# A change to a kernel

A Trainium2 kernel in Tile. Each change is traced through the code before it is run; then its result is given, and at the end why.

## The inputs

From the reference program:

~~~python
D_MODEL = 2048
BATCH = 1
SEQ = 512
DEPTH = 1
MEM_LEN = 256
ML_HEADS = 4
ML_QK = 256
ML_V = 512
ML_CHUNK = 64
CONV_W = 4
ML_QK_W = ML_HEADS * ML_QK
ML_V_W = ML_HEADS * ML_V
FOX_HEADS = 16
FOX_HD = 128
FOX_W = FOX_HEADS * FOX_HD
Q_BLOCK = 128
X_HEADS = 4
X_HD = D_MODEL // X_HEADS
PEER_HEADS = 8
N_KEYS = 128
N_EXPERTS = N_KEYS * N_KEYS
PEER_DK = 256
PEER_TOPK = 16
PEER_TOK_BLOCK = 128
LN_EPS = 1e-5
DN_ALPHA = (2 * DEPTH) ** 0.25
DN_BETA = (8 * DEPTH) ** -0.25
SPLIT_SIZES = (ML_QK_W, ML_QK_W, ML_V_W, ML_V_W, ML_HEADS, ML_HEADS,
               FOX_W, FOX_W, FOX_W, FOX_HEADS, D_MODEL, D_MODEL)
IN_PROJ_W = sum(SPLIT_SIZES)
kernel_name = 'hybrid_mlstm_fox_peer_deepnorm'
F32 = jnp.float32
_drawn_inputs = setup_inputs
def setup_inputs(seed: int = 0) -> dict:
    key = jax.random.key(seed)
    ks = jax.random.split(key, 24)
    nrm = lambda k, shape, s: jax.random.normal(k, shape, F32) * s
    dinv = D_MODEL ** -0.5
    gate_b = jnp.stack([nrm(ks[5], (DEPTH, ML_HEADS), 0.1),
                        jnp.linspace(3.0, 6.0, ML_HEADS)[None, :] + nrm(ks[6], (DEPTH, ML_HEADS), 0.1)], axis=1)
    return {
        'x': jax.random.normal(ks[0], (BATCH, SEQ, D_MODEL), F32),
        'mem': jax.random.normal(ks[1], (BATCH, MEM_LEN, D_MODEL), F32),
        'w_in': nrm(ks[2], (DEPTH, D_MODEL, IN_PROJ_W), dinv),
        'ml_conv_w': nrm(ks[3], (DEPTH, CONV_W, 2 * ML_QK_W), CONV_W ** -0.5),
        'ml_conv_b': nrm(ks[4], (DEPTH, 2 * ML_QK_W), 0.02),
        'ml_gate_b': gate_b,
        'ml_norm_w': 1.0 + nrm(ks[7], (DEPTH, ML_V_W), 0.02),
        'fox_f_b': jnp.linspace(1.0, 4.0, FOX_HEADS)[None, :] + nrm(ks[8], (DEPTH, FOX_HEADS), 0.1),
        'w_branch_ml': nrm(ks[9], (DEPTH, ML_V_W, D_MODEL), ML_V_W ** -0.5 * DN_BETA),
        'w_branch_fox': nrm(ks[10], (DEPTH, FOX_W, D_MODEL), FOX_W ** -0.5 * DN_BETA),
        'w_out': nrm(ks[11], (DEPTH, D_MODEL, D_MODEL), dinv * DN_BETA),
        'w_xq': nrm(ks[12], (DEPTH, D_MODEL, D_MODEL), dinv),
        'w_xkv': nrm(ks[13], (DEPTH, D_MODEL, 2 * D_MODEL), dinv),
        'w_xo': nrm(ks[14], (DEPTH, D_MODEL, D_MODEL), dinv * DN_BETA),
        'peer_wq': nrm(ks[15], (DEPTH, D_MODEL, PEER_HEADS * PEER_DK), dinv),
        'peer_sub_keys': nrm(ks[16], (DEPTH, PEER_HEADS, 2, N_KEYS, PEER_DK // 2), (PEER_DK // 2) ** -0.5),
        'peer_u': nrm(ks[17], (DEPTH, N_EXPERTS, D_MODEL), dinv),
        'peer_v': nrm(ks[18], (DEPTH, N_EXPERTS, D_MODEL), DN_BETA * PEER_HEADS ** -0.5),
        'ln_w': 1.0 + nrm(ks[19], (DEPTH, 3, D_MODEL), 0.02),
        'ln_b': nrm(ks[20], (DEPTH, 3, D_MODEL), 0.02),
    }
def setup_inputs(seed=0):
    import zlib
    import numpy as np
    out = dict(_drawn_inputs(seed))
    spreads = {}
    factors = {'ml_conv_b': 8.0, 'ml_norm_w': 8.0}
    for name, (base, spread) in spreads.items():
        noise = np.random.default_rng([zlib.crc32(name.encode()), seed]).standard_normal(out[name].shape)
        drawn = base * np.exp(spread * noise) if base else spread * noise
        out[name] = __import__('jax').numpy.asarray(drawn.astype(out[name].dtype))
    for name, factor in factors.items():
        out[name] = (out[name] * factor).astype(out[name].dtype)
    return out
~~~

## The kernel

This version passes the check below. Parts that the changes do not touch are left out, as marked.

~~~python
import math
from contextlib import ExitStack
import numpy as np
import concourse.bass as bass
import concourse.tile as tile
from concourse import mybir
from concourse.masks import make_identity
F32 = mybir.dt.float32
F32R = mybir.dt.float32r
BF16 = mybir.dt.bfloat16
I32 = mybir.dt.int32
U32 = mybir.dt.uint32
# ... lines 13 to 16 left out
DRAM = bass.MemoryType.DRAM
P = 128
S = 512
D = 2048
NK = D // P
MEM = 256
H = 256
HB = H // P
# ... lines 25 to 27 left out
X_H, X_D = 4, 512
PH, PKEYS, TOPK = 8, 128, 16
NEG = -1.0e30
ALPHA = 2.0 ** 0.25
EPS = 1e-5
QH, KH, VH, OH = 0, 1024, 2048, 4096
# ... lines 34 to 43 stand in the diff
    NC_ = PKEYS
    with ExitStack() as ctx:
        cp = ctx.enter_context(tc.tile_pool(name="const", bufs=1))
        dp = ctx.enter_context(tc.tile_pool(name="scratch", bufs=1, space=DRAM))
        ps = ctx.enter_context(tc.tile_pool(name="ps", bufs=1, space=PSUM))
        wp = ctx.enter_context(tc.tile_pool(name="w", bufs=1))
        cnt, turn = [0], [0]
        def nm(s):
            cnt[0] += 1
            return f"{s}_{cnt[0]}"
        def pool(name, side=None):
            return tc.tile_pool(name=name, bufs=1, reuse_waits="tile", side=side)
# ... lines 56 to 62 left out
        def pair(pool, tag, bufs, n=512):
            h = pool.tile([P, n], F32R, tag=tag, bufs=bufs, name=nm(tag + "h"))
            l = pool.tile([P, n], F32R, tag=tag, bufs=bufs, name=nm(tag + "l"))
            return h, l
        def parts(a, b, n):
            return [(a[:, i:i + n], b[:, i:i + n]) for i in range(0, 512, n)]
        def drain(g):
            for _ in g:
                pass
        def mix(a, b, n):
            live = True
            for i, _ in enumerate(a):
                if live and i % n == n - 1:
                    live = next(b, 0) is None
# ... lines 77 to 101 left out
        def const_in(name, shape):
            t = cp.tile(shape, F32, tag=name, name="c_" + name)
            nc.gpsimd.dma_start(t, I[name])
            return t
        gbias = const_in("gate_b", [68, 1])
        convw = const_in("conv_w", [P, 16, 4])
        convb = const_in("conv_b", [P, 16])
        normw = const_in("norm_w", [P, 16])
        lnwT = const_in("ln_wT", [P, 3, 16])
        lnbT = const_in("ln_bT", [P, 3, 16])
        cols = cp.tile([P, 2, TB, 4], F32, tag="cols", name="cols")
# ... lines 113 to 126 stand in the diff
        def split_w(raw, i, cost, hold=None):
            ring["n"] += 1
            p = ring["pools"][ring["n"] % len(ring["pools"])]
            hi = p.tile([P, 1024], F32R, tag="whi", bufs=2, name=nm("whi"))
            lo = p.tile([P, 1024], F32R, tag="wlo", bufs=2, name=nm("wlo"))
            src = raw[:, i * 1024:(i + 1) * 1024]
            c = nc.scalar.copy(hi, src)
            if hold is not None:
                after(c, hold)
            s = nc.vector.tensor_sub(lo, src, hi.bitcast(F32))
            for f in ticks:
                f(s, cost)
# ... lines 139 to 141 left out
        def group_ws(src, X, nb, evac):
            src = aps(src)
            n = nb * P
            per = 2 if nb == 2 else 1
            banks = [mm_bank() for _ in range(4 // per)]
            last = 4 * len(src) - 1
            first = {}
            def mm(s, w, x, start=False, stop=False):
                o = banks[s // per][:, (s % per) * n:(s % per + 1) * n]
                i = nc.tensor.matmul(o, w, x, start=start and s % per == 0, stop=stop and s % per == per - 1)
                if s not in first:
                    first[s] = i
                    if s % per:
                        after(i, first[s - 1])
            for kt, ap in enumerate(src):
                raw = load_raw(ap)
                for half in range(2):
                    wh, wl = split_w(raw, half, nb)
                    for kk in range(2):
                        k = 4 * kt + 2 * half + kk
                        xh, xl = X[k]
                        for s in range(4):
                            c = slice(kk * 512 + s * P, kk * 512 + (s + 1) * P)
                            mm(s, wh[:, c], xh, start=k == 0)
                            mm(s, wh[:, c], xl)
                    for kk in range(2):
                        k = 4 * kt + 2 * half + kk
                        xh, xl = X[k]
                        for s in range(4):
                            c = slice(kk * 512 + s * P, kk * 512 + (s + 1) * P)
                            mm(s, wl[:, c], xh, stop=k == last)
                if kt < len(src) - 1:
                    yield
            for b in range(4 // per):
                evac(b, banks[b][:, :per * n])
            yield
        def group_as(src, X, nb, evac):
            src = aps(src)
            banks = [mm_bank() for _ in range(nb)]
            last = 4 * len(src) - 1
            for kt, ap in enumerate(src):
                raw = load_raw(ap)
                for half in range(2):
                    wh, wl = split_w(raw, half, nb)
                    for kk in range(2):
                        k = 4 * kt + 2 * half + kk
                        xh, xl = X[k]
# ... lines 189 to 193 left out
                    for kk in range(2):
                        k = 4 * kt + 2 * half + kk
                        xh, xl = X[k]
# ... lines 197 to 200 left out
                if kt < len(src) - 1:
                    yield
            for t in range(nb):
                evac(t, banks[t])
            yield
# ... lines 206 to 210 left out
        def rstd(o, var, t):
            v, w = t
            nc.vector.tensor_scalar(v, var, EPS, None, op0=ALU.add)
            nc.scalar.activation(w, v, AF.Sqrt)
            nc.vector.reciprocal(w, w)
            nc.vector.tensor_mul(v, v, w)
            nc.vector.tensor_mul(v, v, w)
            nc.vector.tensor_scalar(v, v, -0.5, 1.5, op0=ALU.mult, op1=ALU.add)
            nc.vector.tensor_mul(o, v, w)
# ... lines 220 to 225 stand in the diff
        fxv = dp.tile([4, P, 512], F32, tag="fxv", name="fxv")
        Ad = dp.tile([2, 4, P, 4, 2, MEM], F32, tag="Ad", name="Ad")
        Bd = dp.tile([4, 2, P, 4, 512], F32, tag="Bd", name="Bd")
        x2d = dp.tile([TB, P, 4, 512], F32, tag="x2d", name="x2d")
        gd = dp.tile([P, H // 64, NC_, 64], F32, tag="gd", name="gd")
        gad = dp.tile([NC_ // 2, P, 2 * H], F32, tag="gad", name="gad")
        wi = I["w_in"]
        r0s = ExitStack()
        r0 = r0s.enter_context(pool("r0"))
        def pr0():
            return pair(r0, "Z", 24)
        X0 = []
        def gates_stage(gp):
            gw = gp.tile([P, 16, 68], F32, tag="graw", name="gw")
            nc.scalar.dma_start(gw, I["gate_w"])
            gwh = gp.tile([P, 16, 68], F32R, tag="gwh", name="gwh")
            gwl = gp.tile([P, 16, 68], F32R, tag="gwl", name="gwl")
            split(gwh, gwl, gw)
# ... lines 244 to 248 left out
            raw = load_raw(I["x0T"])
            for q in range(4):
                a, b = pr0()
                split(a, b, raw[:, q * 512:(q + 1) * 512])
                X0.extend(parts(a, b, P))
            for k in range(NK):
                gate_mm(pa[:68, 0:P], k, *X0[k])
            for i in range(4):
                raw = load_raw(I["x1T"][i], 1536)
                for q in range(4):
                    a, b = pair(gp, "gx", 4, 384)
                    split(a, b, raw[:, q * 384:(q + 1) * 384])
                    gate_mm(pa[:68, P:], 4 * i + q, a, b)
            def gt(n):
                return gp.tile([36, S], F32, tag=n, name="g_" + n)
            z, a, e, u, F, gi, M, m = (gt(n) for n in ("z", "a", "e", "u", "F", "gi", "M", "m"))
            nc.scalar.activation(z, pa[:36, :], AF.Identity, bias=gbias[0:36, 0:1])
            nc.scalar.activation(gi[32:36], pa[64:68, :], AF.Identity, bias=gbias[64:68, 0:1])
            nc.vector.scalar_tensor_tensor(a, z, -1.0, z, op0=ALU.mult, op1=ALU.max)
# ... lines 268 to 279 left out
            nc.vector.tensor_tensor_scan(M[s4], gi[s4], gi[s4], 0.0, op0=ALU.max, op1=ALU.max)
            nc.vector.tensor_add(m[s4], F[s4], M[s4])
            nc.scalar.activation(m[s4], m[s4], AF.Exp, scale=-1.0)
            nc.vector.tensor_scalar(M[s4], M[s4], -1.0, None, op0=ALU.mult)
            nc.vector.tensor_scalar(F, F, -1.0, None, op0=ALU.mult)
            nc.gpsimd.dma_start(sc_ml, M[s4])
# ... lines 286 to 315 left out
        def ml0(mp, hT, m0):
            def mt(tag, bufs, n=512):
                return mp.tile([P, n], F32, tag=tag, bufs=bufs, name=nm(tag))
# ... lines 319 to 371 left out
            for g in range(4):
                box = {}
                def ev_g(t, b, box=box):
                    box["g"] = r0.tile([P, 512], F32, tag="Z", bufs=24, name=nm("m0"))
                    nc.scalar.activation(box["g"], b, AF.Sigmoid)
# ... lines 377 to 381 left out
        def fx0(fp, yT, m0, G):
            def ft(tag, bufs, n=512):
                return fp.tile([P, n], F32, tag=tag, bufs=bufs, name=nm(tag))
            for qd in range(4):
# ... lines 386 to 401 left out
                yield from group_as(wi[16 + 3 * qd], X0, 1, ev_q)
                yield from group_as(wi[17 + 3 * qd], X0, 1, ev_k)
# ... lines 404 to 406 left out
                yield from group_as(wi[18 + 3 * qd], X0, 1, ev_v)
                bank = sm_bank()
                j = None
                for s in range(4):
                    sl = slice(s * P, (s + 1) * P)
                    i = nc.tensor.matmul(bank[:, sl], box["q"][:, sl], box["k"][:, sl], start=True, stop=False)
                    if j is not None:
# ... lines 414 to 420 left out
                nc.vector.tensor_reduce(out=st[:, 0:4], in_=pv, axis=AX.X, op=ALU.max, negate=True)
# ... lines 422 to 425 left out
                nc.vector.tensor_tensor(pv, pv, st[:, 8:12].unsqueeze(2).to_broadcast([P, 4, P]), op=ALU.mult)
# ... lines 427 to 432 left out
                a, l = pr0()
                split(a, l, bank)
                yT.extend(parts(a, l, P))
            sg = []
            def ev_g(t, b):
                sg.append(ft("sg", 4))
                nc.scalar.activation(sg[-1], b, AF.Sigmoid)
            for g in range(4):
                yield from group_as(wi[28 + g], X0, 1, ev_g)
            def ev_b(t, b):
                g = len(G) // 4
                nc.vector.tensor_mul(sg[g], sg[g], b)
                nc.vector.tensor_add(sg[g], sg[g], m0[g])
                bank = turn4(sg[g])
                a, l = pr0()
                split(a, l, bank)
                G.extend(parts(a, l, P))
            for g in range(4):
                yield from group_as(I["w_br_fx"][g], yT, 1, ev_b)
        def ml1(mp, X, hpool, hT):
# ... lines 453 to 458 stand in the diff
                    j = 8 * (s // 2) + 2 * h + s % 2
                    t = mt("pre", 3, n + 4)
                    nc.vector.tensor_copy(t[:, 1:4], tail[:, j])
                    nc.scalar.copy(t[:, 4:], b)
                    q = mt("qk", 6, n)
                    conv(q, t, j)
                    nc.scalar.activation(q, q, AF.Silu)
                    qk[s] = q
                vt, ot = {}, {}
                def ev_v(t, b, vt=vt):
                    vt[1 + t] = mt("v", 4)
                    nc.scalar.copy(vt[1 + t], b)
                def ev_o(t, b, ot=ot):
                    ot[t] = mt("o", 3)
                    nc.scalar.activation(ot[t], b, AF.Sigmoid)
                yield from group_ws(wi[3 * h], X, 3, ev_qk)
                yield from group_as(wi[3 * h + 1], X, 3, ev_v)
                kp, vt[0] = mt("kp", 1, 256), mt("vp", 1)
                nc.sync.dma_start(kp, mlk[h])
                nc.sync.dma_start(vt[0], mlv[h])
                nM = mt("nM", 1, n)
                nc.sync.dma_start(nM, sc_ml[h, P:].partition_broadcast(P))
                pts = []
                for sb in range(TB):
                    q0 = max(sb - 1, 0) * P
                    bank = sm_bank()
                    for c in range(2):
                        w = kp[:, c * P:(c + 1) * P] if sb == 0 else qk[2 + c][:, q0:q0 + P]
                        nc.tensor.matmul(bank[:, :n - q0], w, qk[c][:, q0:], start=c == 0, stop=c == 1)
                    p = mt("p", 4, n)
                    decay(p[:, :n - q0], bank[:, :n - q0], nM[:, q0:], sb, h, sb > 0)
                    pts.append((p, q0))
                yield from group_as(wi[3 * h + 2], X, 3, ev_o)
# ... lines 492 to 500 left out
                nc.vector.scalar_tensor_tensor(dn, dn, -1.0, dn, op0=ALU.mult, op1=ALU.max)
# ... lines 502 to 506 left out
                for c in range(4):
                    bank = sm_bank()
                    for t in range(3):
                        nc.tensor.transpose(bank[:, t * P:(t + 1) * P], ot[t][:, c * P:(c + 1) * P], ident)
                    j = h * 4 + c
                    a, b = hpool()
                    nc.scalar.activation(a, bank[:, :n], AF.Copy, scale=normw[:, j:j + 1])
                    nc.vector.scalar_tensor_tensor(b, bank[:, :n], normw[:, j:j + 1], a.bitcast(F32),
# ... lines 515 to 528 stand in the diff
            with pool("fxa", side="right") as fp:
                def ft(tag, bufs, n=512):
                    return fp.tile([P, n], F32, tag=tag, bufs=bufs, name=nm(tag))
                def fox_head(h, q, k, kp, vs, off):
                    nF = ft("nF", 2)
                    nc.sync.dma_start(nF, sc_fx[h].partition_broadcast(P))
                    pr = []
                    for t in range(3):
# ... lines 537 to 548 left out
                        nc.vector.tensor_scalar(st[:, 1:2], st[:, 0:1], -1.0, None, op0=ALU.mult)
                        nc.scalar.activation(p, p, AF.Exp, bias=st[:, 1:2], accum_out=st[:, 2:3])
                        nc.vector.reciprocal(st[:, 3:4], st[:, 2:3])
                        nc.vector.tensor_scalar(p, p, st[:, 3:4], None, op0=ALU.mult)
# ... lines 553 to 571 left out
                    split(a, l, bank[:, :n])
                    yT.append((a, l))
                for qd in range(4):
# ... lines 575 to 584 left out
                    yield from group_ws(wi[16 + 3 * qd], X, 3, ev_q)
                    yield from group_ws(wi[17 + 3 * qd], X, 3, ev_k)
# ... lines 587 to 589 left out
                    yield from group_as(wi[18 + 3 * qd], X, 3, ev_v)
                    for s in range(4):
                        fox_head(4 * qd + s, qs[s], ks[s], kp[:, s * P:(s + 1) * P], vs, s * FX_D)
            with pool("fxg", side="right") as fp:
                sgf = []
                def ev_g(s, b):
                    t = fp.tile([P, n], F32, tag="sg", bufs=16, name=nm("sg"))
                    nc.scalar.activation(t, b, AF.Sigmoid)
                    sgf.append(t)
# ... lines 599 to 611 left out
        class Ends:
# ... lines 613 to 615 left out
            def t(self, tag, bufs, n=512):
                return self.xp.tile([P, n], F32, tag=tag, bufs=bufs, name=nm(tag))
            def residual(self, X_, W, first):
                nb, r = self.nb, self.r
                self.sts = self.xp.tile([P, 2, 32], F32, tag="sts", bufs=3, name=nm("rst"))
                for g in range(4):
                    def ev(t, b, g=g):
                        if first:
                            xr = self.t("row", 2)
                            rows = slice((self.b0 + t) * P, (self.b0 + t + 1) * P)
                            self.ld.dma_start(xr, I["x"][rows, g * 512:(g + 1) * 512])
                            r[t][g] = self.rp.tile([P, 512], F32, tag="r", bufs=4 * nb, name=nm("r"))
                        else:
                            xr = r[t][g]
                        nc.vector.scalar_tensor_tensor(r[t][g], xr, ALPHA, b, op0=ALU.mult, op1=ALU.add)
                        nc.vector.bn_stats(self.sts[:, t, 6 * g:6 * g + 6], r[t][g])
                    yield from group_as(W[g], X_, nb, ev)
            def norm(self, i, o, alloc, dst):
# ... lines 634 to 678 left out
            def attend(self, X1, alloc, PT):
                nb = self.nb
                for hp in range(2):
                    got = {}
                    def ev(t, bank, got=got):
                        p = self.t("p", 2)
                        st = self.xp.tile([P, 6], F32, tag="xst", bufs=4, name=nm("xst"))
                        bv = bank.rearrange("p (h m) -> p h m", h=2)
                        nc.vector.tensor_reduce(out=st[:, 0:2], in_=bv, axis=AX.X, op=ALU.max, negate=True)
                        for h in range(2):
                            sl = slice(h * MEM, (h + 1) * MEM)
                            nc.scalar.activation(p[:, sl], bank[:, sl], AF.Exp, bias=st[:, h:h + 1],
                                                 accum_out=st[:, 2 + h:3 + h])
                        nc.vector.reciprocal(st[:, 4:6], st[:, 2:4])
                        for h in range(2):
                            sl = slice(h * MEM, (h + 1) * MEM)
                            if self.b0:
                                nc.scalar.activation(p[:, sl], p[:, sl], AF.Copy, scale=st[:, 4 + h:5 + h])
                            else:
                                nc.vector.tensor_scalar(p[:, sl], p[:, sl], st[:, 4 + h:5 + h], None, op0=ALU.mult)
                        got[t] = p
                    yield from group_as([Ad[hp, i].rearrange("p a b c -> p (a b c)") for i in range(4)], X1, nb, ev)
                    cpb, w = 4 // nb, nb * P
                    for b in range(nb):
                        bank = sm_bank()
                        for c in range(cpb):
                            s = cpb * b + c
                            for t in range(nb):
                                nc.tensor.transpose(bank[:, c * w + t * P:c * w + (t + 1) * P],
                                                    got[t][:, s * P:(s + 1) * P], ident)
                        a, l = alloc()
                        split(a, l, bank)
                        PT.extend(parts(a, l, w))
        Bv = [[Bd[g, i].rearrange("p a c -> p (a c)") for i in range(2)] for g in range(4)]
        def mem_stage(xp, MT):
            for h in range(X_H):
                KT = []
                def ev_k(b, bank, KT=KT):
                    a, l = pair(xp, "kv", 8)
                    nc.scalar.activation(a, bank, AF.Copy, scale=X_D ** -0.5)
                    nc.vector.scalar_tensor_tensor(l, bank, X_D ** -0.5, a.bitcast(F32),
                                                   op0=ALU.mult, op1=ALU.subtract)
                    KT.extend(parts(a, l, MEM))
                yield from group_ws(I["w_xkv"][h], MT, 2, ev_k)
                for g in range(4):
                    def ev_a(b, bank, g=g, h=h):
                        t = xp.tile([P, 512], F32, tag="mo", bufs=3, name=nm("mo"))
                        nc.scalar.copy(t, bank)
                        nc.gpsimd.dma_start(Ad[h // 2, g, :, 2 * b:2 * b + 2, h % 2],
                                            t.rearrange("p (s c) -> p s c", s=2))
                    yield from group_ws([I["w_xqT"][g, h]], KT, 2, ev_a)
            for h in range(X_H):
                VT = []
                def ev_v(b, bank, VT=VT):
                    a, l = pair(xp, "kv", 8)
                    split(a, l, bank)
                    VT.extend(parts(a, l, MEM))
                yield from group_ws(I["w_xkv"][4 + h], MT, 2, ev_v)
                for g in range(4):
                    def ev_b(m, bank, g=g, h=h):
                        t = xp.tile([P, 512], F32, tag="mo", bufs=3, name=nm("mo"))
                        nc.scalar.copy(t, bank)
                        j = 2 * h + m
                        nc.gpsimd.dma_start(Bd[g, j // 4, :, j % 4], t)
                    yield from group_as([I["w_xo"][g, h]], VT, 2, ev_b)
        class Choice:
            def __init__(self, pl, tp, nb):
# ... lines 746 to 748 left out
                self.gates = pl.tile([P, nb, P], F32, tag="g2", name=nm("sel_g"))
# ... lines 750 to 757 left out
            def select(self, t, h0, sc):
                sel = self.sel
                def w(tag, shape, dt=F32, bufs=2):
                    return self.tp.tile([P] + list(shape), dt, tag=tag, bufs=bufs, name=nm(tag))
# ... lines 762 to 769 left out
                full = [P, 2, 16, 16]
                nc.vector.tensor_tensor(cand, vv[:, :, 0].unsqueeze(3).to_broadcast(full),
                                        vv[:, :, 1].unsqueeze(2).to_broadcast(full), op=ALU.add)
# ... lines 773 to 780 left out
                it = iota[:, 0:16].unsqueeze(1).unsqueeze(1).to_broadcast(full)
                sl = slice(h0 * 16, h0 * 16 + 32)
                for q, n in ((0, "i0"), (1, "i1")):
                    eq = w("eq", [2, 16, 16], bufs=1)
                    nc.vector.tensor_tensor(eq, pf[:, q].unsqueeze(3).to_broadcast(full), it, op=ALU.is_equal)
                    nc.vector.tensor_mul(eq, eq, ii[:, :, q].unsqueeze(2).to_broadcast(full))
                    nc.vector.tensor_reduce(out=sel[n][t][:, sl].rearrange("p (h k) -> p h k", h=2), in_=eq,
                                            axis=AX.X, op=ALU.add)
                nc.vector.tensor_tensor(sel["g"][t][:, sl].rearrange("p (h k) -> p h k", h=2), b,
                                        b[:, :, 0:1].to_broadcast([P, 2, 16]), op=ALU.subtract)
            def soften(self):
                nb = self.nb
                e = self.gates.rearrange("p t (h k) -> p (t h) k", k=16)
                sm = self.tp.tile([P, 8 * nb], F32, tag="s", bufs=2, name=nm("s"))
                nc.scalar.activation(e, e, AF.Exp)
                nc.vector.tensor_reduce(out=sm, in_=e, axis=AX.X, op=ALU.add)
                nc.vector.reciprocal(sm, sm)
                nc.vector.tensor_tensor(e, e, sm.unsqueeze(2).to_broadcast([P, 8 * nb, 16]), op=ALU.mult)
            def run(self, X2, ld):
                tp, nb = self.tp, self.nb
                for g in range(4):
                    qT = {}
                    ks = tp.tile([P, 4, P], F32, tag="keysT", bufs=2, name=nm("keysT"))
                    ld.dma_start(ks, I["keysT"][:, 4 * g:4 * g + 4])
                    def ev_q(b, bank, qT=qT):
                        t = tp.tile([P, 512], F32, tag="qT", bufs=3, name=nm("qT"))
                        nc.scalar.copy(t, bank)
                        if nb == 1:
                            u = tp.tile([P, 512], F32, tag="qT", bufs=3, name=nm("qT"))
                            nc.scalar.copy(u, turn4(t))
                            t = u
                        qT[b] = t
                    if nb == 1:
                        yield from group_as(I["peer_wq"][g], X2, 1, ev_q)
                    else:
                        yield from group_ws(I["peer_wq"][g], X2, 2, ev_q)
                    for t in range(nb):
                        bank = sm_bank()
                        for j in range(4):
                            if nb == 1:
                                w = qT[0][:, j * P:(j + 1) * P]
                            else:
                                o = (j % 2) * H + t * P
                                w = qT[j // 2][:, o:o + P]
                            nc.tensor.matmul(bank[:, j * P:(j + 1) * P], w, ks[:, j], start=True, stop=True)
                        sc = tp.tile([P, 512], F32, tag="sc", bufs=2, name=nm("sc"))
                        yield "s", nc.scalar.copy(sc, bank)
                        self.select(t, 2 * g, sc)
                self.soften()
            def indices(self, t):
                ef = self.tp.tile([P, P], F32, tag="ef", bufs=1, name=nm("ef"))
                nc.vector.scalar_tensor_tensor(ef, self.sel["i0"][0], float(PKEYS), self.sel["i1"][0],
                                               op0=ALU.mult, op1=ALU.add)
# ... lines 834 to 840 stand in the diff
            gat["n"] = gat.get("n", 0) + 1
            if "more" in gat and gat["n"] % 3 == 0:
                return gat["more"].tile([P, D], F32, tag="rows", bufs=1, name=nm(n))
            return gat["pool"].tile([P, D], F32, tag="rows", bufs=2, name=nm(n))
        def gather(table, t, k, s):
            rows = rows_tile("rows")
            i = nc.gpsimd.indirect_dma_start(out=rows, out_offset=None, in_=I[table],
# ... lines 848 to 850 left out
        def start_tok(t):
            x2l = gat["pool"].tile([P, D], F32, tag="x2l", name=nm("x2l"))
            nc.sync.dma_start(x2l, x2d[t].rearrange("p g c -> p (g c)"))
            tok[t] = {"x2l": x2l, "dots": {}}
        def job_u(t, k, s):
# ... lines 856 to 858 left out
            def use(s2):
                dots = tok[t]["dots"]
                if k % GB == 0:
                    dots[k // GB] = gat["pool"].tile([P, 2 * GB], F32, tag="dots", bufs=4, name=nm("dots"))
                d = dots[k // GB]
                if k == 0:
                    tok[t]["acc"] = gat["pool"].tile([P, D], F32, tag="acc", name=nm("gacc"))
                    nc.scalar.mul(tok[t]["acc"], tok[t]["x2l"], ALPHA)
                i = nc.vector.scalar_tensor_tensor(rows, rows, 1.0, tok[t]["x2l"], op0=ALU.mult, op1=ALU.mult,
# ... lines 868 to 873 left out
        def job_v(t, k, s):
            rows = gather("peer_v", t, k, s)
            def use(s2):
                d = tok[t]["dots"][k // GB]
                acc = tok[t]["acc"]
                i = nc.vector.scalar_tensor_tensor(acc, rows, d[:, GB + k % GB:GB + k % GB + 1], acc,
                                                   op0=ALU.mult, op1=ALU.add)
# ... lines 881 to 887 left out
        def fin_tail(a, st, w, b):
            nc.vector.scalar_tensor_tensor(a, a, st[:, 24:25], w, op0=ALU.subtract, op1=ALU.mult)
            nc.vector.scalar_tensor_tensor(a, a, st[:, 26:27], b, op0=ALU.mult, op1=ALU.add)
        lw = []
        def fin_load():
            del lw[:]
            for n in ("ln_w", "ln_b"):
                t = rows_tile("lw")
                nc.sync.dma_start(t, I[n][2].partition_broadcast(P))
                lw.append(t)
        def fin_gathered(t):
            acc = tok[t]["acc"]
            st = gat["pool"].tile([P, 32], F32, tag="fst", bufs=2, name=nm("fst"))
# ... lines 901 to 908 left out
        def add_jobs(t):
            lag = GB + 4
            for k in range(NC_ + lag):
                if k < NC_:
                    jobs.append((job_u, t, k))
                if k >= lag:
                    jobs.append((job_v, t, k - lag))
        def tick(s, cost):
            n = state["n"] = state["n"] + 1
# ... lines 918 to 924 stand in the diff
                state["done"] += 1
                state["later"].append((n + state["lag"], f(t, k, s)))
# ... lines 927 to 932 stand in the diff
        hT, yT, m0, G0 = [], [], [], []
        def first_block():
            with pool("ml0") as mp:
                yield from ml0(mp, hT, m0)
            with pool("fx0") as fp:
                yield from fx0(fp, yT, m0, G0)
            e["xs"] = ExitStack()
# ... lines 940 to 968 stand in the diff
            return pair(ap_, "A", 32, 384)
        X = []
        for i in range(4):
            raw = load_raw(I["x1T"][i], 1536)
            for q in range(4):
                a, b = prA()
                split(a, b, raw[:, q * 384:(q + 1) * 384])
                X.append((a, b))
        def take(g, n):
            for _ in range(n):
                next(g, 0)
        bs = ExitStack()
        hp_ = []
        def prB():
            return pair(hp_[0], "B", 32, 384)
        hT, yT, G = [], [], []
# ... lines 985 to 1003 stand in the diff
        drain(fx1(X, prB, yT, prA, G))
        bs.close()
        ring["pools"].append(ctx.enter_context(pool("w2")))
        bb = ExitStack()
        bp = bb.enter_context(pool("bB"))
        def pr1():
            return pair(bp, "B", 16)
        xs = ExitStack()
        xp = xs.enter_context(pool("xa1"))
        rs = ExitStack()
        e1 = Ends(xp, 1, 1, nc.sync, nc.scalar, rs.enter_context(pool("xr1")))
        e2 = Ends(xp, 2, 2, nc.sync, nc.scalar)
        Gb = [(h[:, :P], l[:, :P]) for h, l in G]
        Gc = [(h[:, P:], l[:, P:]) for h, l in G]
        X1b, X1c, X2b, X2, PTb, PTc = [], [], [], [], [], []
        res = e2.residual(Gc, I["w_out"], True)
        mix(e1.residual(Gb, I["w_out"], True), res, 2)
        e1.norm(0, X1b, pr1, False)
        take(res, 4)
        mix(e1.attend(X1b, pr1, PTb), res, 2)
        drain(res)
        big.close()
        cs = ExitStack()
        cpl = cs.enter_context(pool("x1c", side="right"))
        e2.norm(0, X1c, lambda: pair(cpl, "X", 16), False)
        att = e2.attend(X1c, pr1, PTc)
        mix(e1.residual(PTb, Bv, False), att, 4)
        e1.norm(1, X2b, pr1, True)
        rs.close()
        take(att, 2)
        with pool("pick1") as pp:
            c = Choice(pp, pp, 1)
            mix(c.run(X2b, nc.sync), att, 5)
            c.indices(1)
        drain(att)
        cs.close()
        fpl = ctx.enter_context(pool("x2c", side="right"))
# ... lines 1041 to 1047 stand in the diff
        bb.close()
        gap = ctx.enter_context(pool("gap"))
        gas, at = {}, [0]
        ahead = [min(NC_, max(LOOK, c + 2 * GA - 2)) for c in range(NC_)]
        spilled = {a // 2 for c in range(NC_) for a in range(ahead[c - 1] if c else 0, ahead[c])
                   if a % 2 and a - c >= 2 * GA - 2}
        abank = [None]
        def next_a(hold=None):
# ... lines 1056 to 1059 left out
            bank = abank[0][:, (c % 2) * H:(c % 2 + 1) * H]
            raw = load_raw(I["uT"][c])
            for kt in range(2):
                uh, ul = split_w(raw, kt, 2.1, hold)
                for kk in range(8):
                    k = kt * 8 + kk
                    sl = slice(kk * P, (kk + 1) * P)
                    xh, xl = X2[k]
# ... lines 1068 to 1071 left out
                for kk in range(8):
                    k = kt * 8 + kk
                    sl = slice(kk * P, (kk + 1) * P)
                    i = nc.tensor.matmul(bank, ul[:, sl], X2[k][0], start=False, stop=k == 15)
            abank[1:] = [i]
            if c % 2:
                ga = gap.tile([P, 512], F32, tag="ga", bufs=GA, name=nm("ga"))
# ... lines 1079 to 1083 left out
        pre = ExitStack()
        pp = pre.enter_context(pool("pre", side="right"))
        with pool("topk", side="right") as tp:
            c = Choice(pp, tp, 2)
            for w in c.run(X2, nc.sync):
                if w:
# ... lines 1090 to 1096 stand in the diff
        gp = gs.enter_context(pool("gbuild", side="right"))
        selT = {n: gp.tile([P, H], F32, tag=n + "T", name=n + "T") for n in ("i0", "i1", "g")}
        for t in range(HB):
            bank = o_bank()
            tt = slice(t * P, (t + 1) * P)
            for j, n in enumerate(("i0", "i1", "g")):
                nc.tensor.transpose(bank[:, j * P:(j + 1) * P], sel[n][t], ident)
            for j, n in enumerate(("i0", "i1", "g")):
                nc.vector.tensor_copy(selT[n][:, tt], bank[:, j * P:(j + 1) * P])
            for half in range(2):
                stage = [gp.tile([P, 64, 64], F32, tag="stage", bufs=3, name=nm("stage")) for _ in range(2)]
                for q in range(16):
                    ta = t * P + half * 64 + q * 4
# ... lines 1110 to 1125 stand in the diff
                        nc.scalar.copy(stage[ch][:, :, q * 4:q * 4 + 4], bv[:, ch * 64:ch * 64 + 64])
                for ch in range(2):
                    nc.scalar.dma_start(gd[:, 2 * t + half, ch * 64:ch * 64 + 64], stage[ch])
        gs.close()
# ... lines 1130 to 1150 stand in the diff
        fst = {}
        def stage_o(c0, dh, fill):
            banks = [[o_bank() for g in range(2)] for t in range(HB)]
            for jj in range(J // 2):
                raw = load_raw(I["vD"][c0 // 2 + jj, dh])
                for j in range(2):
                    c = c0 + 2 * jj + j
                    vh, vl = split_w(raw, j, 2.0)
# ... lines 1159 to 1162 left out
                    a, b = hs[c]
# ... lines 1164 to 1169 left out
                    for t in range(HB):
                        tt = slice(t * P, (t + 1) * P)
                        for g in range(2):
                            gs_ = slice(g * 512, (g + 1) * 512)
                            nc.tensor.matmul(banks[t][g], a[:, tt], vl[:, gs_], start=False, stop=c == c0 + J - 1)
                    fill(dh * J + 2 * jj + j)
            last = c0 + J == NC_
            if last and dh == 0:
                if state["done"] < len(jobs):
                    raise RuntimeError(f"{len(jobs) - state['done']} jobs left")
            if last and dh:
                while state["later"]:
                    state["later"].pop(0)[1](state["s"])
                fin_load()
            for t in range(HB):
                for g in range(2):
                    o = acc[t][:, dh * 1024 + g * 512:dh * 1024 + (g + 1) * 512]
                    if c0 == 0:
                        nc.vector.scalar_tensor_tensor(o, o, ALPHA, banks[t][g], op0=ALU.mult, op1=ALU.add)
                    else:
                        nc.vector.tensor_add(o, o, banks[t][g])
                if last:
                    if t not in fst:
                        fst[t] = mn.tile([P, 32], F32, tag="fst", bufs=2, name=nm("fst"))
# ... lines 1194 to 1206 left out
        for c0 in range(0, NC_, J):
# ... lines 1208 to 1242 left out
    gb = np.zeros((68, 1), np.float32)
# ... lines 1244 to 1265 left out
def kernel(**inputs):
# ... lines 1267 to 1269 left out
    arrays, I = {}, {}
    for name, a in layout({n: np.asarray(v) for n, v in inputs.items()}).items():
        arrays["in_" + name] = a = np.ascontiguousarray(a)
        I[name] = nc.dram_tensor("in_" + name, a.shape, mybir.dt.from_np(a.dtype), kind="ExternalInput").ap()
# ... lines 1274 to 1278 left out
~~~

## The check

Each version is built for the chip and then run in the instruction-level simulator with its race detector on. The run must end, and the outputs must be finite and agree with the reference within bounds. A version can fail by a data race, a semaphore race, a deadlock, NaN or inf, wrong values, a read of memory that it has not written, or a refusal by the build. The simulator fills memory that was never written with NaN and refuses most reads of bytes that still belong to an earlier tile. Tile gives a tile its slot at its first write; tiles of one tag take their slots in the order in which the code first writes them, while other ready work may be reordered; a deadlock over slots is found when the kernel is built. The race detector takes semaphore waits and drains, with what follows from them, as order. Queue order serves between TensorE's matmuls and transposes, except in the row-tile case below; on another engine it does not order a compute instruction's write after an earlier compute instruction's read, whatever the distance. It also counts as data races, when nothing orders them, two engines on one PSUM bank and 32-partition quadrant, reads included; two matmuls from different row tiles of one tiling mode into one bank and quadrant; and two Pool instructions in which different Q7 cores both read or both write the same 16 partitions, the cores being counted from each operand's start partition. A wait on an engine's compute instruction covers its earlier compute instructions. Most reads of SBUF or PSUM bytes last written under another tensor's name are refused, padding included.

## Change 1, to the kernel above

~~~diff
--- before.py
+++ after.py
@@ -34,10 +34,10 @@
 MLI, MLF = 6144, 6148
 FQ, FK, FV, FF = 6152, 8200, 10248, 12296
 GML, GFX = 12312, 14360
-J = 8
+J = 16
 GB = 8
-LOOK = 44
-GA = 9
+LOOK = 60
+GA = 7
 MIX = 4
 def build(tc, I, out):
     nc = tc.nc
@@ -113,14 +113,17 @@
         ei = [cp.tile([P, P], I32, tag=f"ei{t}", name=f"ei{t}") for t in range(2)]
         gg = [cp.tile([P, P], F32, tag=f"gg{t}", name=f"gg{t}") for t in range(2)]
         ticks = []
-        raws = {"n": 0, "pools": [wp], "bufs": (2, 2)}
+        raws = {"n": 0, "pools": [wp]}
         def split(hi, lo, src):
             nc.scalar.copy(hi, src)
             return nc.vector.tensor_sub(lo, src, hi.bitcast(F32))
         def load_raw(src, n=2048):
             raws["n"] += 1
-            p = raws["pools"][raws["n"] % len(raws["pools"])]
-            raw = p.tile([P, 2048], F32, tag="raw", bufs=raws["bufs"][p is not wp], name=nm("raw"))
+            if jobs and state["done"] >= len(jobs) and "more" not in gat and raws["n"] % 2:
+                raw = rows_tile("raw")
+            else:
+                p = raws["pools"][raws["n"] % len(raws["pools"])]
+                raw = p.tile([P, 2048], F32, tag="raw", bufs=1 if p is raws.get("one") else 2, name=nm("raw"))
             nc.sync.dma_start(raw[:, :n], src)
             return raw
         ring = {"n": 0, "pools": [wp]}
@@ -220,6 +223,7 @@
         sc_ml = dp.tile([4, S], F32, tag="sc_ml", name="sc_ml")
         sc_fx = dp.tile([16, S], F32, tag="sc_fx", name="sc_fx")
         mg = dp.tile([16, P, 384], F32, tag="mg", name="mg")
+        sgd = dp.tile([16, P, 384], F32, tag="sgd", name="sgd")
         mlk = dp.tile([ML_H, P, 256], F32, tag="mlk", name="mlk")
         mlv = dp.tile([ML_H, P, 512], F32, tag="mlv", name="mlv")
         fxk = dp.tile([4, P, 512], F32, tag="fxk", name="fxk")
@@ -453,6 +457,12 @@
             n = 384
             def mt(tag, bufs, n=512):
                 return mp.tile([P, n], F32, tag=tag, bufs=bufs, name=nm(tag))
+            for g in range(4):
+                def ev_g(s, b, g=g):
+                    t = mt("qk", 6, n)
+                    nc.scalar.activation(t, b, AF.Sigmoid)
+                    nc.scalar.dma_start(sgd[g * 4 + s], t)
+                yield from group_ws(wi[12 + g], X, 3, ev_g)
             for h in range(ML_H):
                 qk = {}
                 def ev_qk(s, b, h=h, qk=qk):
@@ -515,14 +525,12 @@
                                                    op0=ALU.mult, op1=ALU.subtract)
                     hT.append((a, b))
             for g in range(4):
-                sg = {}
-                def ev_g(s, b, sg=sg):
-                    sg[s] = mt("qk", 6, n)
-                    nc.scalar.activation(sg[s], b, AF.Sigmoid)
+                sg = [mt("qk", 6, n) for _ in range(4)]
+                for q in range(4):
+                    nc.sync.dma_start(sg[q], sgd[g * 4 + q])
                 def ev_b(s, b, sg=sg, g=g):
                     nc.vector.tensor_mul(sg[s], sg[s], b)
                     nc.scalar.dma_start(mg[g * 4 + s], sg[s])
-                yield from group_ws(wi[12 + g], X, 3, ev_g)
                 yield from group_ws(I["w_br_ml"][g], hT, 3, ev_b)
         def fx1(X, ypool, yT, galloc, G):
             n = 384
@@ -834,7 +842,7 @@
                 nc.vector.tensor_copy(ei[t], ef)
                 nc.vector.tensor_copy(gg[t], self.sel["g"][0])
         jobs = []
-        state = {"done": 0, "credit": 0.0, "rate": 0.0, "later": [], "n": 0, "lag": 2}
+        state = {"done": 0, "credit": 0.0, "rate": 0.0, "later": [], "n": 0, "lag": 2, "mult": 1.0}
         gat = {}
         tok = {}
         def rows_tile(n):
@@ -918,7 +926,7 @@
             state["s"] = s
             while state["later"] and state["later"][0][0] <= n:
                 state["later"].pop(0)[1](s)
-            state["credit"] = min(state["credit"] + state["rate"] * cost, 2.0)
+            state["credit"] = min(state["credit"] + state["rate"] * cost * state["mult"], 2.0)
             while state["credit"] >= 1.0 and state["done"] < len(jobs):
                 state["credit"] -= 1.0
                 f, t, k = jobs[state["done"]]
@@ -927,6 +935,8 @@
         def set_rate(units):
             state["rate"] = (len(jobs) - state["done"]) / units
             state["credit"] = 0.0
+        ms_ = ExitStack()
+        mtp = ms_.enter_context(pool("memt", side="right"))
         wx = ExitStack()
         raws["pools"].append(wx.enter_context(pool("wx", side="right")))
         ring["pools"].append(raws["pools"][1])
@@ -940,29 +950,29 @@
             e["x"] = Ends(e["xs"].enter_context(pool("xa0")), 0, 1, nc.gpsimd, nc.gpsimd)
             yield from e["x"].residual(G0, I["w_out"], True)
         e = {}
-        with pool("memt", side="right") as tp:
-            MT = []
-            for i in range(2):
-                raw = load_raw(I["memT"][i])
-                for q in range(4):
-                    a, b = pair(tp, "M", 16)
-                    split(a, b, raw[:, q * 512:(q + 1) * 512])
-                    MT += parts(a, b, MEM)
-            with pool("mem", side="right") as xp:
-                ms = mem_stage(xp, MT)
-                for _ in range(3):
-                    next(ms)
-                with pool("gates", side="right") as gp:
-                    gates_stage(gp)
-                mix(first_block(), ms, MIX)
-                X1, X2, PT = [], [], []
-                e["x"].norm(0, X1, pr0, False)
-                for _ in range(4):
-                    next(ms, 0)
-                mix(e["x"].attend(X1, pr0, PT), ms, 1)
-                drain(ms)
+        MT = []
+        for i in range(2):
+            raw = load_raw(I["memT"][i])
+            for q in range(4):
+                a, b = pair(mtp, "M", 16)
+                split(a, b, raw[:, q * 512:(q + 1) * 512])
+                MT += parts(a, b, MEM)
+        with pool("mem", side="right") as xp:
+            ms = mem_stage(xp, MT)
+            for _ in range(3):
+                next(ms)
+            with pool("gates", side="right") as gp:
+                gates_stage(gp)
+            mix(first_block(), ms, MIX)
+            X1, X2, PT = [], [], []
+            e["x"].norm(0, X1, pr0, False)
+            for _ in range(4):
+                next(ms, 0)
+            mix(e["x"].attend(X1, pr0, PT), ms, 1)
+            drain(ms)
         wx.close()
         del raws["pools"][1:], ring["pools"][1:]
+        ms_.close()
         big = ExitStack()
         ap_ = big.enter_context(pool("bigA", side="right"))
         def prA():
@@ -985,19 +995,19 @@
         mls = ExitStack()
         ml = ml1(mls.enter_context(pool("ml1", side="right")), X, prB, hT)
         take(ml, 2)
-        drain(e["x"].residual(PT, Bv, False))
+        mix(e["x"].residual(PT, Bv, False), ml, 2)
         e["x"].norm(1, X2, pr0, True)
         e["xs"].close()
         take(ml, 2)
         with pool("pick0") as pp:
             c = Choice(pp, pp, 1)
-            mix(c.run(X2, nc.gpsimd), ml, 4)
+            mix(c.run(X2, nc.gpsimd), ml, 1)
             c.indices(0)
         r0s.close()
         gat["pool"] = ctx.enter_context(pool("gat"))
         hp_.append(bs.enter_context(pool("bigB")))
         add_jobs(0)
-        set_rate(900.0)
+        set_rate(800.0)
         ticks.append(tick)
         drain(ml)
         mls.close()
@@ -1041,7 +1051,8 @@
         while state["done"] < len(jobs):
             raise RuntimeError(f"{len(jobs) - state['done']} jobs left")
         add_jobs(1)
-        set_rate(1040.0)
+        set_rate(940.0)
+        state["mult"] = 0.5
         drain(e2.residual(PTc, Bv, False))
         e2.norm(1, X2, lambda: pair(fpl, "X", 16), True)
         xs.close()
@@ -1090,7 +1101,7 @@
                     for _ in range(3):
                         next_a(w[1])
         sel = c.sel
-        state["lag"] = 3
+        state["lag"], state["mult"] = 3, 1.0
         def o_bank():
             return mm_bank()
         gs = ExitStack()
@@ -1110,16 +1121,16 @@
                     bank = o_bank()
                     full = [P, 4, P]
                     it = iota.unsqueeze(1).to_broadcast(full)
-                    o1 = gp.tile(full, F32, tag="o1", bufs=2, name=nm("o1"))
+                    o1 = gp.tile(full, F32, tag="o1", bufs=3, name=nm("o1"))
                     nc.vector.tensor_tensor(o1, selT["i1"][:, ta:ta + 4].unsqueeze(2).to_broadcast(full), it,
                                             op=ALU.is_equal)
-                    o0 = gp.tile(full, F32, tag="o0", bufs=2, name=nm("o0"))
+                    o0 = gp.tile(full, F32, tag="o0", bufs=3, name=nm("o0"))
                     nc.vector.tensor_tensor(o0, selT["i0"][:, ta:ta + 4].unsqueeze(2).to_broadcast(full), it,
                                             op=ALU.is_equal)
                     for u in range(4):
                         hold = nc.scalar.activation(o0[:, u], o0[:, u], AF.Copy, scale=selT["g"][:, ta + u:ta + u + 1])
                         nc.tensor.matmul(bank[:, u * P:(u + 1) * P], o1[:, u], o0[:, u], start=True, stop=True)
-                    if q % 4 == 3:
+                    if q % 2:
                         next_a(hold)
                     bv = bank.rearrange("p (t c) -> p c t", t=4)
                     for ch in range(2):
@@ -1130,21 +1141,19 @@
         pre.close()
         mn = ctx.enter_context(pool("main"))
         gat["more"] = mn
-        raws["pools"] = [wp, mn]
+        raws["pools"], raws["one"] = [wp, mn, wp], mn
         acc = [mn.tile([P, D], F32, tag=f"acc{t}", name=f"acc{t}") for t in range(HB)]
-        hs, gates = {}, [None]
+        hs = {}
         def stage_h(c):
-            if c % 4 == 0:
-                gt = mn.tile([P, H // 64, 4, 64], F32, tag="G", bufs=2, name=nm("G"))
-                nc.sync.dma_start(gt, gd[:, :, c:c + 4])
-                gates[0] = gt
+            gt = mn.tile([P, H // 64, 2, 64], F32, tag="G", bufs=2, name=nm("G"))
+            nc.sync.dma_start(gt, gd[:, :, c:c + 2])
             if c // 2 in spilled:
                 ga = mn.tile([P, 512], F32, tag="gb", bufs=1, name=nm("gb"))
                 nc.sync.dma_start(ga, gad[c // 2])
             else:
                 ga = gas.pop(c // 2)
             gv = ga.rearrange("p (c b t) -> p c b t", c=2, t=64)
-            nc.vector.tensor_mul(gv, gv, gates[0][:, :, c % 4:c % 4 + 2].rearrange("p b c t -> p c b t"))
+            nc.vector.tensor_mul(gv, gv, gt.rearrange("p b c t -> p c b t"))
             a, b = pair(mn, "hp", J + 2)
             split(a, b, ga)
             hs[c], hs[c + 1] = parts(a, b, H)
~~~

### Trace

**Step 1: the diff, hunk by hunk.**
- Constants: `J` 8→16, `LOOK` 44→60, `GA` 9→7.
- `load_raw`: every odd load may use tag `rows` of `gat["pool"]`. Tag `raw` has 1 buffer in the pool `raws["one"]`.
- New DRAM tile `sgd` [16, P, 384].
- `ml1`: the gate groups `wi[12+g]` move to the front, through tag `qk` and `sgd`, and are read back in the branch loop.
- `mult` enters `state` and the credit.
- `memt` is opened before `wx` and closed after it.
- `ml` is interleaved with `residual` (2) and `c.run` (1). The rates become 800 and 940, with `mult` 0.5 and then 1.0.
- Gate build: `o0`/`o1` get 3 buffers, and `next_a` runs at every odd `q`.
- `stage_h`: one `G` tile per two chunks. `raws["pools"]` becomes `[wp, mn, wp]`.

**Step 2: names.** `load_raw` names `jobs`, `state`, `gat` and `rows_tile`, all defined further down. The first printed call is the `memT` loop, which follows those definitions. `state["mult"]` is in the dictionary before any tick. Every name resolves.

**Step 3: `sgd`.** For g = 0..3 and s = 0..3, `sgd[g * 4 + s]` is written with [P, 384]. The branch loop reads `sgd[g * 4 + q]`, so all 16 entries are written earlier in code under the same name. The DMAs use different queues, scalar and sync, and the Trainium skill says a queue orders nothing between DMAs. Both touch a pool tile, so Tile places the semaphore wait. For tag `qk`, with 6 buffers, the second trip's tiles 2 and 3 wait for `mg` stores of the first trip. Those depend on the first trip's matmuls and `sgd` loads, not on the second trip, so no cycle forms.

**Step 4: is `hp_[0]` read before it exists?** `prB` reads `hp_[0]`, filled after `pick0`. Advances of `ml` before that:
- `take(ml, 2)`: 2.
- `residual` with `Bv` of two pieces yields 4·2 = 8; every second one gives 4.
- `take`: 2.
- `c.run` yields 4·(4+1) = 20; each gives one, so 20.

The sum is 28. `ml1` uses 16 for the gates and 4+4+4 for head 0, also 28. Advance 28 stops at the last `yield` of the `ev_o` group, and `hpool()` is reached on advance 29. By then `hp_.append(...)` has run. It fits exactly.

**Step 5: pool stacks.** On the right: `memt`, `wx`, `mem`, `gates`. They close as gates, mem, `wx.close()`, `ms_.close()`: last in, first out. The same pools are live at the peak.

**Step 6: can a raw in the `rows` tag wait on itself?** A raw DMA may need the slot of a gathered tile whose `use(s2)` is issued in a later tick. If the hidden lines order that use after `s2`, and `s2` reads this raw, a cycle forms. The dangerous case is the last job issued in a second-half tick with its neighbour one tick before, followed by an odd load.
- Jobs: 128 + 128 = 256, rate 256/800 = 0.32, cost 3, so 0.96 per tick.
- Ticks left in `ml1` and `fx1`: 20 groups of 8 in `ml1`, less 56, gives 104. `fx1` gives 160 if its left-out part holds 8 groups. Together 264, with credit total 253.44 and 253 jobs issued.
- `e1.residual` then adds 0.32 four times: job 254 at tick 266, total 254.72 at tick 268. `res` adds 0.64: job 255 at tick 269, nominal total 256.00 at tick 270, a second half.

So rounding decides. In doubles 0.32·3 lands on the double just below 0.96 (a tie resolved to even), which is a multiple of 2^-52. The additions are then exact, and 264 of them fall about 42 units of 2^-52 short. The few 0.32 and 0.64 additions cannot make that up. Job 256 goes out at tick 271, a first half, after job 255's use has been popped (269+2). The next raw load follows tick 272 and finds that slot free. Job 256's use, at tick 273, holds the other slot. No cycle, provided the hidden group count is 8.

**Step 7: the `lw` tiles.** `fin_load` also takes two `rows` tiles. Whether block 0 calls it is in left-out lines; the printed call comes after `"more"` is set, where `load_raw` avoids `rows`.

**Step 8: are all jobs issued for block 1?** The requirement is 940 units. At `mult` 0.5: residual 32 and `c.run` 64 give 48, and 24 `next_a` calls at 4.2 give about 50. In the gate build, 2·2·8 = 32 calls give 134. The remaining 72 chunks give about 302. `stage_o` gives 512 − 32 = 480 by the check. The sum is about 1014 > 940, so the `RuntimeError` is not raised.

**Step 9: look-ahead.** Calls before main are 24+32 = 56, plus left-out initial ones, against `LOOK` = 60; the old figures were 40 and 44. `ahead[0]` = 60. Odd a ≥ 13 are spilled, leaving pairs 0..5 in 6 of 7 `ga` slots and one slot for spills. For c ≥ 49 the newest a is c+11, not spilled, again 6 pairs. The loop around `stage_h` is left out.

**Step 10: `hp` slots.** `pair` takes both tiles from one tag, so `J + 2` = 18 buffers are 9 pairs, or 18 chunks. One block of 16 and one pair ahead fit.

**Step 11: space.** Main: `hp` +8 tiles of 2 KiB = +16,384 B; `G` −4,096; `raw` in `mn` −8,192; `ga` −4,096. Net 0. Gate build: `o0` and `o1` +4,096, `ga` −4,096. Net 0.

**Step 12: `G` shapes.** `gd[:, :, c:c + 2]` is [P, 4, 2, 64], the tile's own shape. Rearranged to p c b t it is [P, 2, 4, 64], equal to `gv`. `tensor_mul` has both inputs in SBUF, spanning the same partitions.

**Step 13: weighing.** No fault is certain on the printed lines. The riskiest new access is the raw load in tag `rows`. It is closed by the due test `state["later"][0][0] <= n` with the tick count of step 6, though part of that rests on left-out groups. Deadlock is the runner-up. The forecast is that the version passes.

Verdict before the run: it passes the check (chance of passing: 75 in 100).

### Result

The version passed the check.

## Why change 1 passed

A near version deadlocked:

~~~text
DeadlockException: Deadlock detected!
Tile gb_5619_32846 (needed by I-32847, InstDMACopy from kernel.py::1154) is waiting for a slot of tag 'gb' of pool 'main' (bufs=1); all of that tag's slots are held by gb_5608_32795.
Tile hph_5525_32325 (needed by I-32327, InstTensorCopy from kernel.py::118) is waiting for a slot of tag 'hp' of pool 'main' (bufs=10); all of that tag's slots are held by hph_5482_32095, hph_5490_32141, hph_5500_32190, hph_5508_32235, hph_5517_32281, hpl_5483_32096, hpl_5491_32142, hpl_5501_32191, hpl_5509_32236, hpl_5518_32282.
[cut]
~~~

From that version to this one:

~~~diff
--- before.py
+++ after.py
@@ -38,5 +38,5 @@
 GB = 8
 LOOK = 60
-GA = 9
+GA = 7
 MIX = 4
 def build(tc, I, out):
@@ -114,5 +114,5 @@
         gg = [cp.tile([P, P], F32, tag=f"gg{t}", name=f"gg{t}") for t in range(2)]
         ticks = []
-        raws = {"n": 0, "pools": [wp], "bufs": (2, 2)}
+        raws = {"n": 0, "pools": [wp]}
         def split(hi, lo, src):
             nc.scalar.copy(hi, src)
@@ -124,5 +124,5 @@
             else:
                 p = raws["pools"][raws["n"] % len(raws["pools"])]
-                raw = p.tile([P, 2048], F32, tag="raw", bufs=raws["bufs"][p is not wp], name=nm("raw"))
+                raw = p.tile([P, 2048], F32, tag="raw", bufs=1 if p is raws.get("one") else 2, name=nm("raw"))
             nc.sync.dma_start(raw[:, :n], src)
             return raw
@@ -1142,12 +1142,10 @@
         mn = ctx.enter_context(pool("main"))
         gat["more"] = mn
-        raws["pools"] = [wp, mn]
+        raws["pools"], raws["one"] = [wp, mn, wp], mn
         acc = [mn.tile([P, D], F32, tag=f"acc{t}", name=f"acc{t}") for t in range(HB)]
-        hs, gates = {}, [None]
+        hs = {}
         def stage_h(c):
-            if c % 4 == 0:
-                gt = mn.tile([P, H // 64, 4, 64], F32, tag="G", bufs=2, name=nm("G"))
-                nc.sync.dma_start(gt, gd[:, :, c:c + 4])
-                gates[0] = gt
+            gt = mn.tile([P, H // 64, 2, 64], F32, tag="G", bufs=2, name=nm("G"))
+            nc.sync.dma_start(gt, gd[:, :, c:c + 2])
             if c // 2 in spilled:
                 ga = mn.tile([P, 512], F32, tag="gb", bufs=1, name=nm("gb"))
@@ -1156,6 +1154,6 @@
                 ga = gas.pop(c // 2)
             gv = ga.rearrange("p (c b t) -> p c b t", c=2, t=64)
-            nc.vector.tensor_mul(gv, gv, gates[0][:, :, c % 4:c % 4 + 2].rearrange("p b c t -> p c b t"))
-            a, b = pair(mn, "hp", J // 2 + 2)
+            nc.vector.tensor_mul(gv, gv, gt.rearrange("p b c t -> p c b t"))
+            a, b = pair(mn, "hp", J + 2)
             split(a, b, ga)
             hs[c], hs[c + 1] = parts(a, b, H)
~~~

The place most easily broken is the `hp` tag in pool `main`. `J` went from 8 to 16, and `stage_o` reads `hs[c]` for all chunks from `c0` to `c0 + J - 1` for `dh` 0 and again for `dh` 1. A block's halves must therefore all stay live. Each `stage_h` takes one `pair`, two tiles of one tag that hold two chunks. A block of 16 chunks needs 8 pairs, or 16 tiles. The passing line `pair(mn, "hp", J + 2)` gives 18, one pair more than the block.

The near version had `J // 2 + 2`, which is 10 tiles or 5 pairs, enough for 10 chunks. Its message shows exactly that: `hp` with bufs=10, held by five `hph` and five `hpl` tiles, while hph_5525_32325 waits at I-32327, the copy in `split`. The sixth pair cannot get a slot until the `dh` 1 pass has read the first pair, and that pass comes after the `dh` 0 pass, which cannot finish without the later chunks. The `gb` wait is likely a consequence: the one `gb` slot is freed only after `split(a, b, ga)` has read it.

The deciding rule is the message's slot rule, applied to live tiles counted from the code. Tile found the cycle while building, so nothing reached a chip.

The trace in hindsight. The forecast was right. Step 10 decided it: 18 buffers are 9 pairs, 18 chunks, against a block of 16 and one pair ahead. 

Step 6 rested on a guessed group count in `fx1` and on a rounding argument that no run shows. Step 8 and step 9 rested partly on left-out `next_a` calls and the left-out loop around `stage_h`; step 7 on left-out callers of `fin_load`. The pass settles for this build that no slot cycle arises in `rows`, `ga` or `hp`, and that the jobs do not run out of ticks. Step 13 named the `rows` load as the riskiest, whereas the near version broke on `hp`.

To carry over. When a block length such as `J` grows, count the tiles of each tag that must stay live through every pass over the block, with `pair` counting as two tiles for two chunks, and compare with `bufs`.
